# A change to a kernel

A Trainium2 kernel in Tile. Each change is traced through the code before it is run; then its result is given, and at the end why.

## The inputs

From the reference program:

~~~python
D_MODEL = 2048
BATCH = 1
SEQ = 512
DEPTH = 2
N_MIXERS = 2
GRID_W = 64
N_META = 16
NORM_EPS = 1e-6
ATTN_HEADS = 16
ATTN_KV_HEADS = 8
ATTN_GROUP = ATTN_HEADS // ATTN_KV_HEADS
ATTN_HEAD_DIM = 128
ATTN_WIDTH = ATTN_HEADS * ATTN_HEAD_DIM
ATTN_KV_WIDTH = ATTN_KV_HEADS * ATTN_HEAD_DIM
ATTN_IN = 2 * ATTN_WIDTH + 2 * ATTN_KV_WIDTH
Q_BLOCK = 128
ROPE_THETA = 10000.0
ROPE_AXIS_DIM = ATTN_HEAD_DIM // 2
GLA_HEADS = 4
GLA_KEY_DIM = D_MODEL // 2
GLA_VALUE_DIM = D_MODEL
GLA_HEAD_K = GLA_KEY_DIM // GLA_HEADS
GLA_HEAD_V = GLA_VALUE_DIM // GLA_HEADS
GLA_GATE_RANK = 16
GLA_GATE_NORMALIZER = 16.0
GLA_CHUNK = 64
GLA_IN = 2 * GLA_KEY_DIM + 2 * GLA_VALUE_DIM + 2 * GLA_GATE_RANK
N_ATTN_LAYERS = (DEPTH + 1) // 2
N_GLA_LAYERS = DEPTH // 2
kernel_name = "hybrid_attn_gla_interleaved_encoder"
_drawn_inputs = setup_inputs
def setup_inputs(seed: int = 0) -> dict:
    key = jax.random.key(seed)
    ks = jax.random.split(key, 13)
    f32 = jnp.float32
    nrm = lambda k, shape, scale: jax.random.normal(k, shape, f32) * scale
    return {
        "x": nrm(ks[0], (BATCH, SEQ, D_MODEL), 1.0),
        "meta_tokens": nrm(ks[1], (N_META, D_MODEL), 1.0),
        "pre_norm": 1.0 + nrm(ks[2], (DEPTH, D_MODEL), 0.02),
        "post_norm": 1.0 + nrm(ks[3], (DEPTH, D_MODEL), 0.02),
        "attn_w_in": nrm(ks[4], (N_ATTN_LAYERS, D_MODEL, ATTN_IN), D_MODEL ** -0.5),
        "attn_q_norm": 1.0 + nrm(ks[5], (N_ATTN_LAYERS, ATTN_HEAD_DIM), 0.02),
        "attn_k_norm": 1.0 + nrm(ks[6], (N_ATTN_LAYERS, ATTN_HEAD_DIM), 0.02),
        "attn_w_out": nrm(ks[7], (N_ATTN_LAYERS, ATTN_WIDTH, D_MODEL), ATTN_WIDTH ** -0.5),
        "gla_w_in": nrm(ks[8], (N_GLA_LAYERS, D_MODEL, GLA_IN), D_MODEL ** -0.5),
        "gla_gk_up": nrm(ks[9], (N_GLA_LAYERS, 2, GLA_GATE_RANK, GLA_KEY_DIM), GLA_GATE_RANK ** -0.5),
        "gla_gk_bias": nrm(ks[10], (N_GLA_LAYERS, 2, GLA_KEY_DIM), 0.1),
        "gla_o_norm": 1.0 + nrm(ks[11], (N_GLA_LAYERS, GLA_HEAD_V), 0.02),
        "gla_w_out": nrm(ks[12], (N_GLA_LAYERS, GLA_VALUE_DIM, D_MODEL), GLA_VALUE_DIM ** -0.5),
    }
def setup_inputs(seed=0):
    import zlib
    import numpy as np
    out = dict(_drawn_inputs(seed))
    spreads = {}
    factors = {'attn_k_norm': 2.782, 'gla_o_norm': 4.811}
    for name, (base, spread) in spreads.items():
        noise = np.random.default_rng([zlib.crc32(name.encode()), seed]).standard_normal(out[name].shape)
        drawn = base * np.exp(spread * noise) if base else spread * noise
        out[name] = __import__('jax').numpy.asarray(drawn.astype(out[name].dtype))
    for name, factor in factors.items():
        out[name] = (out[name] * factor).astype(out[name].dtype)
    return out
~~~

## The kernel

This version passes the check below. Parts that the changes do not touch are left out, as marked.

~~~python
import heapq
from itertools import chain
from contextlib import ExitStack
import concourse.bass as bass
import concourse.tile as tile
from concourse import bass_utils, mybir
from concourse.masks import make_identity
from concourse._compat import with_exitstack
F32 = mybir.dt.float32
F32R = mybir.dt.float32r
I32 = mybir.dt.int32
AF = mybir.ActivationFunctionType
ALU = mybir.AluOpType
AX = mybir.AxisListType
PSUM = bass.MemoryType.PSUM
DRAM = bass.MemoryType.DRAM
P = 128
D = 2048
KT = D // P
SEQ = 512
META = 16
T = SEQ + META
HALF = T // 2
EPS = 1e-6
HALVES = ((0, HALF), (HALF, T))
REAL = ((0, SEQ),)
HEADS = 16
KV = 8
# ... lines 29 to 35 stand in the diff
    def after(self, dt, fn):
        self.n += 1
        heapq.heappush(self.heap, (self.t + dt, self.n, fn))
    def pop(self):
        t, _, fn = heapq.heappop(self.heap)
        self.t = max(self.t, t)
        fn()
    def step(self, cost):
        end = self.t + cost
        while self.heap and self.heap[0][0] <= end:
            self.pop()
        self.t = max(self.t, end)
    def drive(self, gen):
        h = {"done": False}
        def go():
            try:
                dt = next(gen)
            except StopIteration:
                h["done"] = True
                return
            self.after(dt, go)
        self.after(0.0, go)
        return h
    def finish(self, *hs):
        while not all(h["done"] for h in hs):
# ... lines 61 to 66 left out
    ctx: ExitStack,
    tc: tile.TileContext,
    x, meta_tokens, pre_norm, post_norm, attn_w_in, attn_q_norm, attn_k_norm, attn_w_out,
    gla_w_in, gla_gk_up, gla_gk_bias, gla_o_norm, gla_w_out, rope_cos, rope_sin, out,
):
    nc = tc.nc
    V, A, G, PE = nc.vector, nc.scalar, nc.gpsimd, nc.tensor
    clk = Clock()
    def pool(stack, name, bufs=1, **kw):
        return stack.enter_context(tc.tile_pool(name=name, bufs=bufs, reuse_waits="tile", **kw))
    const = pool(ctx, "const")
    scratch = pool(ctx, "scratch", space=DRAM)
    upool = pool(ctx, "upool")
    wpool = pool(ctx, "wpool", 3)
    ps_p = pool(ctx, "ps_p", 3, space=PSUM)
# ... lines 82 to 88 stand in the diff
    with tc.high_priority():
        A.preload_act_table_set("natural_log_exp_and_others")
    ident = const.tile([P, P], F32, name="ident")
    make_identity(nc, ident)
    ones = const.tile([P, P], F32, name="ones")
    V.memset(ones, 1.0)
    ones_r = const.tile([P, P], F32R, name="ones_r")
    V.tensor_copy(ones_r, ones)
    cols = const.tile([P, P], F32, name="cols")
    def col(i):
        return cols[:, i:i + 1]
    PRE, POST, BIAS, ONORM, QN, KN = 0, 32, 64, 80, 84, 85
    uh = upool.tile([P, KT, T], F32R, name="uh")
    ul = upool.tile([P, KT, T], F32R, name="ul")
    def split(hi, lo, src):
        A.copy(hi, src)
        V.tensor_tensor(lo, src, hi.bitcast(F32), op=ALU.subtract)
    def rsqrt_inplace(t):
        A.activation(t, t, AF.Ln)
        A.activation(t, t, AF.Exp, scale=-0.5)
    def sigmoid(o, g):
        A.activation(o, g, AF.Exp, scale=-1.0)
        A.activation(o, o, AF.Ln, bias=1.0)
        A.activation(o, o, AF.Exp, scale=-1.0)
    def weights(src, ahead=AHEAD, queue=nc.sync, own=None):
        n = src.shape[-1]
        with tc.high_priority(ahead):
            raw = wpool.tile([P, 1024], F32, tag="wraw", name="wraw", bufs=2)
# ... lines 117 to 121 left out
    def three(ps, wh, wl, k, a, b, first, last):
        PE.matmul(ps, wh, uh[:, k, a:b], start=first, stop=False)
        PE.matmul(ps, wh, ul[:, k, a:b], start=False, stop=False)
        PE.matmul(ps, wl, uh[:, k, a:b], start=False, stop=last)
    def project(src, c0, parts, evac, last_k=None, ws=None):
        ws = ws or [weights(src[:, k0:k0 + 8, c0:c0 + P]) for k0 in (0, 8)]
        for a, b in parts:
            ps = ps_p.tile([P, 512], F32, tag="pp", name="pp")[:, :b - a]
            for k in range(KT):
                wh, wl = ws[k // 8]
                three(ps, wh[:, k % 8], wl[:, k % 8], k, a, b, k == 0, k == KT - 1)
                clk.step(3 * (b - a + 7) / 2400)
                if last_k and (a, b) == parts[-1]:
                    last_k(k)
            evac(ps, a, b)
    def group(srcs, accs, extra, ahead=AHEAD, halves=0, units=None):
        units = units or {}
        order = [(k, p) for p in (0, 1) for k in range(halves)] + [(k, None) for k in range(halves, KT)]
        for k, part in order:
# ... lines 141 to 145 left out
            for ps, i, off, a, b in accs:
                if part is not None and (a, b) != HALVES[part]:
# ... lines 148 to 152 left out
    T1, T3, T4, T2 = range(0, 4 * HALF, HALF)
    KH = KT // 2
    def combine(th, tl, xs, raw=None, n_raw=0, pace=2.4):
# ... lines 156 to 161 left out
        for k in range(KH):
            x = xs[k % len(xs)]
            u = [t[:, k:k + KH + 1:KH].bitcast(F32) for t in (uh, ul)]
            if k >= n_raw:
                V.tensor_tensor(x.rearrange("p (j t) -> p j t", j=2), *u, op=ALU.add)
            q = x.rearrange("p (j t) -> p j t", j=4)
            V.tensor_tensor(q[:, 0:2], q[:, 1::2], q[:, 0:2], op=ALU.subtract)
            V.tensor_tensor(q[:, 3], q[:, 3], q[:, 0], op=ALU.subtract)
            V.tensor_tensor(q[:, 2], q[:, 2], q[:, 3], op=ALU.subtract)
            split(th[:, k], tl[:, k], x)
            load(k + len(xs))
            yield pace
    def seven(src, c, ys, th, tl, free, ps_x):
        def quarter(t, i, j):
            with tc.high_priority(AHEAD + 200):
                nc.sync.dma_start(out=t.rearrange("p (k n) -> p k n", n=P),
                                  in_=src[:, j * KH:(j + 1) * KH, c + i * P:c + (i + 1) * P])
            return t
        def parts(raw):
            with tc.high_priority(AHEAD):
                hi = wpool.tile([P, 1024], F32R, tag="whi", name="whi")
                lo = wpool.tile([P, 1024], F32R, tag="wlo", name="wlo")
# ... lines 184 to 190 stand in the diff
                ps = ps_x.tile([P, 512], F32, tag="x", name="px")[:, :HALF]
            bh, bl = b
            for k in range(KH):
                PE.matmul(ps, w[0][:, k], bh[:, k], start=k == 0 and not more, stop=False, skip_group_check=more)
                PE.matmul(ps, w[0][:, k], bl[:, k], start=False, stop=False, skip_group_check=more)
                PE.matmul(ps, w[1][:, k], bh[:, k], start=False, stop=k == KH - 1,
                          skip_group_check=more)
                clk.step(3 * (HALF + 7) / 2400)
            return ps
        def add(o, ps, y):
            with tc.high_priority(AHEAD + 100):
                V.tensor_tensor(o, ps, y, op=ALU.add)
        def of_u(j, n):
            a, b = HALVES[n]
            return [t[:, j * KH:(j + 1) * KH, a:b] for t in (uh, ul)]
        def of_t(o):
            return [t[:, :, o:o + HALF] for t in (th, tl)]
        a11, a21, a22, s, a12, spare = free
        for t, i, j in ((a11, 0, 0), (a12, 0, 1), (a21, 1, 0), (a22, 1, 1)):
            quarter(t, i, j)
        y1, y2 = ys
        l, r = slice(0, HALF), slice(HALF, T)
        w1 = parts(a11)
        w6 = parts(a12)
        sums(s, a21, a22, ALU.add)
        sums(a21, a11, a21)
        sums(a11, s, a11)
        w2 = parts(a11)
        p1 = ps_p.tile([P, 512], F32, tag="pp", name="pp")[:, :HALF]
        product(w1, of_u(0, 0), p1)
        A.copy(y1[:, l], p1)
        add(y1[:, l], product(w6, of_u(1, 0)), y1[:, l])
        product(w2, of_t(T2), p1, True)
        A.copy(y1[:, r], p1)
        p5 = product(parts(s), of_t(T1))
        A.copy(y2[:, r], p5)
        sums(a11, a12, a11)
        product(parts(a21), of_t(T3), p1, True)
        add(y2[:, r], p1, y2[:, r])
        product(parts(a11), of_u(1, 1), p5, True)
        add(y1[:, r], p5, y1[:, r])
        product(parts(a22), of_t(T4), p1, True)
        A.copy(y2[:, l], p1)
        return [spare, a21, a12, a11, s, a22]
    w_in0 = attn_w_in[0].rearrange("(k p) n -> p k n", p=P)
# ... lines 236 to 238 left out
    TOK = [(t, t * P, P if t < 4 else META) for t in range(5)]
# ... lines 240 to 243 left out
    erow = c0.tile([P, T], F32, name="erow")
    rcol = c0.tile([P, 5], F32, name="rcol")
    def take(wcol):
        qws.append(qws.pop(0))
# ... lines 248 to 253 left out
    def rotate(qw, qs):
# ... lines 255 to 257 left out
        G.tensor_tensor(qw, qw, cos, op=ALU.mult)
        G.tensor_tensor(qs, qs, sin, op=ALU.mult)
        G.tensor_tensor(qw, qw, qs, op=ALU.add)
    def rope(qw, sq, outs, steps):
        rotate(qw, wk.tile([P, T], F32, tag="qs", name="qs"))
        sh = wk.tile([P, T], F32R, tag="sh", name="sh", bufs=1)
        sl = wk.tile([P, T], F32R, tag="sl", name="sl", bufs=1)
        split(sh, sl, sq)
        f = sq
        def sums(a, b):
# ... lines 268 to 270 left out
            with tc.high_priority(AHEAD):
                V.scalar_tensor_tensor(f[:, a:b], ps, 1.0 / P, erow[:, a:b], op0=ALU.mult, op1=ALU.add)
        def late():
# ... lines 274 to 277 left out
        for step, part in zip(steps, HALVES):
            clk.after(step, lambda part=part: sums(*part))
        clk.after(steps[2], late)
    def qk_tiles(p, n):
        kh, kl = [p.tile([P, T], F32R, name=f"k{w}{n}") for w in "hl"]
        qh, ql = [p.tile([P, 2 * T], F32R, name=f"q{w}{n}") for w in "hl"]
        outs = ([(kh, kl, 0, T)], [(qh[:, :T], ql[:, :T], 0, T)],
                [(qh[:, Q1:], ql[:, Q1:], 0, SEQ), (qh[:, T:Q1], ql[:, T:Q1], SEQ, T)])
        return (qh, ql, kh, kl), outs
    Q1 = T + META
    qws = [c0.tile([P, T], F32, name=f"qw{i}") for i in range(3)]
    vt = c0.tile([P, T], F32, name="vt")
# ... lines 290 to 293 left out
    ps_t = pool(st, "ps_t", 2, space=PSUM)
    rows = sp.tile([P, P], F32, name="rows")
    rows0 = sp.tile([KT, P], F32, name="rows0")
    G.memset(rows, 0.0)
    nc.sync.dma_start(out=rows0, in_=pre_norm[0].rearrange("(r p) -> r p", p=P))
    xt = sp.tile([P, 4, D], F32, name="xt")
    xm = sp.tile([META, D], F32, name="xm")
# ... lines 301 to 304 left out
    raw0, raw1 = [wpool.tile([P, 1024], F32, tag="wraw", name="wraw", bufs=2) for _ in range(2)]
    unit0 = {(i, 0): [wpool.tile([P, 1024], F32R, tag=t, name=t) for t in ("whi", "wlo")] for i in range(2)}
    def load_w(i, k, m, queue=nc.sync):
        raw, c, n = ((raw0, 2048, P), (raw1, 0, 256))[i]
        queue.dma_start(out=raw[:, k * n:(k + m) * n].rearrange("p (k n) -> p k n", n=n),
                        in_=w_in0[:, k:k + m, c:c + n])
    def split_w(i, k, m):
# ... lines 312 to 314 left out
        if i and k == 0:
            G.tensor_copy(hi, raw[:, c])
            G.tensor_tensor(lo, raw[:, c], hi.bitcast(F32), op=ALU.subtract)
# ... lines 318 to 329 left out
    warm = ps_t.tile([P, 512], F32, tag="t", name="warm")
    for _ in range(13):
        PE.matmul(warm[:, :P], ones_r, ones_r, start=True, stop=True)
    accs, banks = [], []
    for i, (si, off) in enumerate(((0, 0), (1, 0), (1, P))):
        for j, (a, b) in enumerate(HALVES):
# ... lines 336 to 341 left out
            accs.append((ps, si, off, a, b))
            banks.append((i, ps, a, b))
    with tc.high_priority():
        ct = accs[-1][0]
        PE.transpose(ct[:, :KT], rows0, ident[:KT, :KT])
        pre0 = sp.tile([P, KT], F32, name="pre0")
        A.copy(pre0, ct[:, :KT])
# ... lines 349 to 354 left out
    def meta():
        mt = ps_t.tile([P, 512], F32, tag="t", name="mt")[:, :KT * META].rearrange("p (k m) -> p k m", m=META)
        for k in range(KT):
            PE.transpose(mt[:, k], xm[:, k * P:(k + 1) * P], ident[:META, :META])
        h0m = sp.tile([P, KT, META], F32, name="h0m")
        V.tensor_copy(h0m, mt)
        nc.gpsimd.dma_start(out=h0_d[:, :, SEQ:].rearrange("k p m -> p k m"), in_=h0m)
        um = sp.tile([P, KT, META], F32, name="um")
        V.tensor_tensor(um, h0m, pre0.unsqueeze(2).broadcast_to([P, KT, META]), op=ALU.mult)
# ... lines 364 to 367 left out
    def start_k(k):
        pt = ps_t.tile([P, 512], F32, tag="t", name="pt")
        for t in range(4):
            PE.transpose(pt[:, t * P:(t + 1) * P], xs[t][:, k * P:(k + 1) * P], ident)
# ... lines 372 to 374 left out
        h0 = s2.tile([P, SEQ], F32, tag="h0", name="h0", bufs=6)
        A.copy(h0, pt)
        nc.gpsimd.dma_start(out=h0_d[k][:, :SEQ], in_=h0)
        if k >= 4 and todo:
            square(*todo.pop(0), pt)
        if k >= 8 and todo:
            square(*todo.pop(0), None)
    todo = [(q, t) for q in range(4) for t in range(5)]
    def square(q, t, pt):
        n, c = TOK[t][2], q * 512
        xq, total = xs[t][:, c:c + 512], ssq[:n, t, q:q + 1]
        if pt is not None:
            A.activation(pt[:n], xq, AF.Square, accum_out=total)
        else:
            junk = s2.tile([P, 512], F32, tag="junk", name="junk", bufs=1)[:n]
# ... lines 390 to 409 left out
    group([(w_in0, 2048, P), (w_in0, 0, 256)], accs, start, 0, halves=3,
          units={(i, 0): [t.rearrange("p (k n) -> p k n", n=n) for t in unit0[i, 0]] for i, n in ((0, P), (1, 256))})
    ct = ps_t.tile([P, 512], F32, tag="t", name="ct")
    PE.transpose(ct[:, :P], rows, ident)
    V.tensor_copy(cols, ct[:, :P])
    V.tensor_scalar(col(QN), col(QN), SCALE, None, op0=ALU.mult)
    for i, ps, a, b in banks:
        A.copy(qws[i][:, a:b], ps)
    V.reduce_sum(ss, ssq, axis=AX.X)
    V.tensor_scalar(ss, ss, 1.0 / D, EPS, op0=ALU.mult, op1=ALU.add)
    V.tensor_copy(rcol, ss)
    rsqrt_inplace(rcol)
    mrow = [ps_t.tile([P, 512], F32, tag="t", name="mrow") for _ in range(2)]
    for t, c, n in TOK:
        dg = s2.tile([P, P], F32, tag="dg", name="dg", bufs=5)
        V.tensor_scalar(dg, ident, ss[:, t:t + 1], None, op0=ALU.mult)
        PE.matmul(mrow[0][:, c:c + n] if t < 4 else mrow[1][:, :n], ones, dg[:, :n], start=True, stop=True)
    V.tensor_copy(rrow[:, :SEQ], mrow[0])
    V.tensor_copy(rrow[:, SEQ:], mrow[1][:, :META])
    V.tensor_scalar(erow, rrow, EPS, None, op0=ALU.mult)
# ... lines 430 to 436 left out
    th, tl = [ta.tile([P, KH, 4 * HALF], F32R, name=f"t0{w}") for w in "hl"]
    quarters = [ta.tile([P, 4 * HALF], F32, name=f"x0{i}") for i in range(4)]
    yp = pool(la, "yp0")
    fr = pool(la, "fr0")
    ps_t = pool(ps0, "ps_t0", 2, space=PSUM)
    ps_x = pool(la, "ps_x0", 3, space=PSUM)
    def first_group():
        for qw, w in zip(qws, (KN, QN, QN)):
# ... lines 445 to 447 left out
            for a, b in HALVES:
                parts = fr.tile([P, 2, HALF], F32R, tag="qs", name="shl")
                sh, sl = parts[:, 0], parts[:, 1]
                split(sh, sl, sq[:, a:b])
                yield 4.4
                ps = ps_t.tile([P, 512], F32, tag="t", name="ssq")[:, :HALF]
                PE.matmul(ps, ones_r, sh, start=True, stop=False)
                PE.matmul(ps, ones_r, sl, start=False, stop=True)
                V.scalar_tensor_tensor(sq[:, a:b], ps, 1.0 / P, erow[:, a:b], op0=ALU.mult, op1=ALU.add)
                yield 0.2
            rotate(qw, fr.tile([P, T], F32, tag="qs", name="qs"))
            rsqrt_inplace(sq)
            yield 9.4
            V.tensor_tensor(qw, qw, sq, op=ALU.mult)
            yield 0.4
    def y_tiles():
        return [yp.tile([P, T], F32, tag=f"y{i}", name=f"y{i}") for i in range(2)]
    built = clk.drive(combine(th, tl, quarters))
    for h in range(3):
        y = yp.tile([P, T], F32, tag=f"y{h % 2}", name="y")
        project(w_in0, 4096 + h * P, HALVES, lambda ps, a, b: A.copy(y[:, a:b], ps))
        nc.gpsimd.dma_start(out=g_d[h], in_=y)
        if h == 1:
# ... lines 471 to 485 stand in the diff
    ps_s = pool(ps0, "ps_s", space=PSUM)
    ps_o = pool(ps0, "ps_o", space=PSUM)
    wk = pool(l0, "wk0", 2)
    pk = pool(l0, "pk0")
    qks = [qk_tiles(pk, i) for i in range(2)]
    for qw, outs in zip(qws, qks[0][1]):
        for hi, lo, a, b in outs:
            split(hi, lo, qw[:, a:b])
# ... lines 494 to 513 stand in the diff
                PE.transpose(ps[:, t * P:(t + 1) * P], vt[:, t * P:(t + 1) * P], ident)
            for t in range(4):
                pst = ps[:, t * P:(t + 1) * P]
                A.activation(vh[:, t, :], pst, AF.Copy, scale=rcol[:, t:t + 1])
                V.scalar_tensor_tensor(vl[:, t, :], pst, rcol[:, t:t + 1], vh[:, t, :].bitcast(F32),
                                       op0=ALU.mult, op1=ALU.subtract)
            pm = ps_t.tile([P, 512], F32, tag="t", name="vpm")[:META, :P]
            PE.transpose(pm, vt[:, SEQ:T], ident)
            rm = rcol[:META, 4:5]
            A.activation(vm[0:META], pm, AF.Copy, scale=rm)
# ... lines 524 to 548 stand in the diff
            nc.gpsimd.dma_start(out=og_d[h], in_=og)
    def silu(gr):
        gs = wa.tile([P, T], F32, tag="gs", name="gs", bufs=2)
        sigmoid(gs, gr)
        G.tensor_tensor(gs, gs, gr, op=ALU.mult)
        return gs
    def gate(h, last_k=None):
        gr = wa.tile([P, T], F32, tag="gr", name="gr", bufs=2)
# ... lines 557 to 563 stand in the diff
            PE.matmul(s[:, i], ql, kh[:, a:b], start=False, stop=False)
            PE.matmul(s[:, i], qh, kl[:, a:b], start=False, stop=True)
        mx = wa.tile([P, 1], F32, tag="mx", name="mx")[:n]
        sm = wa.tile([P, 1], F32, tag="sm", name="sm")[:n]
        V.reduce_max(mx, s, axis=AX.XY, negate=True)
# ... lines 569 to 585 stand in the diff
            A.copy(pmt[:, c:c + m], pm[:, qc:qc + m])
            V.tensor_tensor(pmt[64:, c:c + m], pm[64:, qc:qc + m], pmt[64:, c:c + m].bitcast(F32), op=ALU.subtract)
    def p_tiles():
        ph = wa.tile([P, 4, 272], F32R, tag="ph", name="ph")
# ... lines 590 to 596 stand in the diff
        for t in range(4):
            PE.matmul(o, vh[:, t, :], ph[:, t, :n], start=(t == 0), stop=False)
# ... lines 599 to 644 stand in the diff
            nxt = qkv(g + 1)
# ... lines 646 to 652 stand in the diff
        if g + 1 < KV:
            clk.finish(att, stored)
            qk, vv = nxt
            held = o_sb
    clk.finish(stored)
    last_gs = [gate(14)]
    slots = qws + [vt] + [wk.tile([P, T], F32, tag=tag, name="ogr") for tag in ("qs", "sq")]
    NS = len(slots)
    def load_og(k):
        if k < 14:
            nc.sync.dma_start(out=slots[k % NS], in_=og_d[k])
    def reload(k):
        if k < 14:
            og = slots[k % NS]
        else:
            if k == 14:
                clk.finish(att)
            og = o_sb[k - 14]
# ... lines 671 to 676 left out
    last_gs.append(gate(15, lambda k: reload(k - 10) if 10 <= k < 10 + EARLY else None))
    accs0, banks0 = [], []
    for m in range(2):
        for j, (a, b) in enumerate(HALVES):
            ps = (ps_t.tile([P, 512], F32, tag="t", name="po") if m and j else
                  ps_p.tile([P, 512], F32, tag="pp", name="pp"))[:, :b - a]
            accs0.append((ps, 0, m * P, a, b))
            banks0.append((m, ps, a, b))
    group([(w_out0, 0, 256)], accs0, lambda k, _: reload(k) if k >= EARLY else None)
# ... lines 686 to 691 left out
    G.memset(ups.bitcast(F32), 0.0)
    la = ExitStack()
    yp = pool(la, "yp", 2)
    quarters = [yp.tile([P, 4 * HALF], F32, name=f"x{i}", bufs=1) for i in range(2)]
    acc = yp.tile([P, T], F32, name="acc", bufs=1)
    sx = ExitStack()
    xp = pool(sx, "xp")
    th, tl = [xp.tile([P, KH, 4 * HALF], F32R, name=f"s{w}") for w in "hl"]
    xs = quarters + [xp.tile([P, 4 * HALF], F32, name=f"xs{i}") for i in range(2)]
    def y_tile(i):
        return yp.tile([P, T], F32, tag=f"y{i}", name=f"y{i}")
    def outgoing(m, y, a, b):
        if m == 0:
            A.activation(acc[:, a:b], y[:, a:b], AF.Square)
        else:
            sq = xp.tile([P, T], F32, tag="sq", name="sq", bufs=2)[:, :b - a]
            A.activation(sq, y[:, a:b], AF.Square)
            G.tensor_tensor(acc[:, a:b], acc[:, a:b], sq, op=ALU.add)
        if b == T:
            nc.gpsimd.dma_start(out=y_d[m], in_=y)
    ys = [y_tile(i) for i in range(2)]
    for m, ps, a, b in banks0:
        A.copy(ys[m][:, a:b], ps)
        outgoing(m, ys[m], a, b)
    ps0.close()
    ps_x = pool(sx, "ps_x2", 4, space=PSUM)
    built = clk.drive(combine(th, tl, xs, og_d, 6, 3.0))
    for m in range(2, 5):
        y = y_tile(m % 2)
        def plain(ps, a, b):
            A.copy(y[:, a:b], ps)
            outgoing(m, y, a, b)
        project(w_out0, m * P, HALVES, plain)
    clk.finish(built)
    free = [wpool.tile([P, 1024], F32, tag="wraw", name="wraw", bufs=2) for _ in range(2)]
    free += [q[:, :1024] for q in xs]
    for m in range(5, KT - 3, 2):
        ys = [y_tile(i) for i in range(2)]
        free = seven(w_out0, m * P, ys, th, tl, free, ps_x)
        for i in range(2):
            outgoing(m + i, ys[i], 0, T)
# ... lines 733 to 735 left out
    t2 = pool(tr, "t2", 2)
    hs = [tp.tile([P, T], F32, name=f"h{k}") for k in range(KT)]
    for m in range(KT - 3):
        clk.after(6.0 + 1.25 * m, lambda m=m: nc.gpsimd.dma_start(out=hs[m], in_=y_d[m]))
# ... lines 740 to 743 left out
    G.memset(wl.bitcast(F32), 0.0)
    for d in range(2):
        split(wl[:, :, d * 32:d * 32 + 16], wl[:, :, 64 + d * 32:80 + d * 32], wr[:, :, d * 16:d * 16 + 16])
    for t in lrs:
        G.memset(t.bitcast(F32), 0.0)
    fold = tp.tile([P, 64], F32, name="fold")
    for r in (0, 64):
        V.tensor_copy(fold[r:r + 64], ident[r:r + 64, r:r + 64])
    def squares(m, ps, a, b):
        A.copy(hs[m][:, a:b], ps)
        sq = t2.tile([P, HALF], F32, tag="sq", name="sq")
        A.activation(sq, ps, AF.Square)
        if m < KT - 1:
            G.tensor_tensor(acc[:, a:b], acc[:, a:b], sq, op=ALU.add)
        return sq
    ps_g = pool(tr, "ps_g1", space=PSUM)
    ps_t = pool(tr, "ps_t1", space=PSUM)
    def mean_rsqrt(row, parts, a, b):
        ps = ps_t.tile([P, 512], F32, tag="t", name="ssq")[:, :b - a]
        for i, p in enumerate(parts):
            PE.matmul(ps, ones, p, start=(i == 0), stop=(i == len(parts) - 1))
        V.tensor_scalar(row[:, a:b], ps, 1.0 / D, EPS, op0=ALU.mult, op1=ALU.add)
        rsqrt_inplace(row[:, a:b])
    rings = [q[:, i * HALF:(i + 1) * HALF] for q in quarters for i in range(4)]
    def ring():
        rings.append(rings.pop(0))
        return rings[-1]
    def residual(k, a, b):
# ... lines 772 to 775 left out
        V.tensor_tensor(h, h, h0, op=ALU.add)
        A.activation(hi, h, AF.Copy, scale=col(PRE + KT + k))
        V.scalar_tensor_tensor(ul[:, k, a:b], h, col(PRE + KT + k), hi.bitcast(F32), op0=ALU.mult, op1=ALU.subtract)
    accs1, banks1 = [], []
    for i in range(2):
        for a, b in HALVES:
            ps = ps_g.tile([P, 512], F32, name=f"g{i}{a}")[:, :b - a]
            accs1.append((ps, 0, i * P, a, b))
            banks1.append((i, ps, a, b))
    plr = [(ps_p.tile([P, 512], F32, tag="pp", name="plr")[:, :b - a], a, b) for a, b in HALVES]
    def low_products():
        for k, part in behind:
            for ps, a, b in plr[slice(None) if part is None else slice(part, part + 1)]:
# ... lines 789 to 792 left out
    def low_rank(k, part):
        ahead(1)
        low_products()
        behind.append((k, part))
        if part != 0 and k % 4 == 3:
            for i, t in enumerate((2, 3, 4)):
                clk.after(1.2 + 0.8 * i, lambda t=t: token_major(k - 3, t))
    s1 = tp.tile([P, 5, 4], F32, name="s1")
    V.memset(s1, 1.0)
    def token_major(k, t):
        _, c, n = TOK[t]
        turn[0] += 1
        ps = (ps_p.tile([P, 512], F32, tag="pp", name="ht") if turn[0] % 2 and spare[0] else
              ps_t.tile([P, 512], F32, tag="t", name="ht"))[:n]
        for j in range(4):
            PE.transpose(ps[:, j * P:(j + 1) * P], hs[k + j][:, c:c + n], ident)
        hb = t2.tile([P, 512], F32, tag="hb", name="hb", bufs=4)[:n]
        A.activation(hb, ps, AF.Square, accum_out=s1[:n, t, k // 4:k // 4 + 1])
        if t < 4:
            A.copy(hb, ps)
            nc.gpsimd.dma_start(out=h1_d[t][:, k * P:(k + 4) * P], in_=hb)
    turn, spare = [0], [True]
    def evac(ps, a, b):
        sq = squares(m, ps, a, b)
        if m == KT - 1:
            if a == 0:
                clk.after(3.5, lambda: mean_rsqrt(r0, [acc[:, a:b], sq], a, b))
                clk.after(5.0, lambda: side.append(clk.drive(residuals())))
            else:
                clk.after(3.2, lambda: mean_rsqrt(r0, [acc[:, a:b], sq], a, b))
    TAIL, NB = 3, 10
    side = []
    tasks = [(k, a, b) for a, b in HALVES for k in range(KT)]
    def ahead(n):
        for _ in range(n):
            if tasks:
                residual(*tasks.pop(0))
    def residuals():
        for k in range(KT):
            ahead(1)
            yield 0.6
            if k % 4 == 3:
                for t in range(2):
                    clk.after(3.2 + t, lambda k=k, t=t: token_major(k - 3, t))
            yield 0.6
    own = [None] * 3 + [[tp.tile([P, 1024], F32R, name=f"own{i}{w}") for w in "hl"] for i in range(3)]
    kept = {}
    for part in HALVES:
        for m in range(KT - TAIL, KT):
# ... lines 842 to 844 left out
            project(w_out0, m * P, (part,), evac, ws=kept[m])
# ... lines 846 to 849 left out
    def y_tiles():
        return [yp.tile([P, T], F32, tag=f"y{i}", name=f"y{i}") for i in range(2)]
    ys = y_tiles()
    for i, ps, a, b in banks1:
        A.copy(ys[i][:, a:b], ps)
    lt = r0
    def second_norm():
        V.reduce_sum(r1col, s1, axis=AX.X)
        V.tensor_scalar(r1col, r1col, 1.0 / D, EPS, op0=ALU.mult, op1=ALU.add)
        rsqrt_inplace(r1col)
        rows4 = ps_t.tile([P, 512], F32, tag="t", name="mrow")
        for t, c, n in TOK:
            dg = ring()[:, :P]
            V.tensor_scalar(dg, ident, r1col[:, t:t + 1], None, op0=ALU.mult)
            ps = rows4[:, c:c + n] if t < 4 else ps_p.tile([P, 512], F32, tag="pp", name="mrow")[:, :n]
            PE.matmul(ps, ones, dg[:, :n], start=True, stop=True)
        A.copy(r1row[:, :SEQ], rows4)
        A.copy(r1row[:, SEQ:], ps)
        for ps, a, b in plr:
            V.tensor_tensor(lt[:, a:b], ps, r1row[:, a:b], op=ALU.mult)
    def to_dram(n, c, scale, parts):
        y = yp.tile([P, T], F32, tag=f"y{n % 2}", name="y")
# ... lines 872 to 875 left out
        project(w_in1, c, parts, evac)
    clk.after(5.0, second_norm)
    to_dram(0, 1024, 1.0, HALVES)
    for a, b in HALVES:
        ps = ps_t.tile([P, 512], F32, tag="t", name="lrf")[:64, :b - a]
        PE.matmul(ps, fold, lt[:, a:b], start=True, stop=True)
        for d in range(2):
            pd, t = ps[d * 32:d * 32 + 16], lrs[d]
            A.copy(t[0:16, a:b], pd)
            A.copy(t[32:48, a:b], pd)
# ... lines 886 to 890 left out
    ps_x = pool(la, "ps_x1", 3, space=PSUM)
    th, tl = [ta.tile([P, KH, 4 * HALF], F32R, name=f"t{w}") for w in "hl"]
    quarters += [ta.tile([P, 4 * HALF], F32, name=f"x{i}") for i in range(2, 4)]
    def up_rows(h, ur):
        ur = ur.rearrange("p (d n) -> p d n", d=2)
        nc.sync.dma_start(out=ur, in_=gla_gk_up[0, :, :, h * 256:(h + 1) * 256].rearrange("d r n -> r d n"))
        yield 4.0
        A.copy(ups[0:16], ur)
        A.copy(ups[64:80], ur)
        V.tensor_tensor(ups[32:48], ur, ups[0:16].bitcast(F32), op=ALU.subtract)
    def token_rows(ys, vc):
        c = slice(vc * P, (vc + 2) * P)
        for ts in ((0, 1), (2, 3), (4,)):
            yield 3.2
            ps = ps_v.tile([P, 512], F32, tag="v", name="vps")
            for n, t in enumerate(ts):
                _, a, m = TOK[t]
                for i in range(2):
                    PE.transpose(ps[:m, (2 * n + i) * P:(2 * n + i + 1) * P], ys[i][:, a:a + m], ident)
            for n, t in enumerate(ts):
                m = TOK[t][2]
                st = sa.tile([P, 256], F32, tag="st", name="st", bufs=4)[:m]
                A.activation(st, ps[:m, n * 256:(n + 1) * 256], AF.Copy, scale=r1col[:m, t:t + 1])
                nc.gpsimd.dma_start(out=v_d[t][:m, c], in_=st)
    built = clk.drive(combine(th, tl, quarters))
    clk.drive(up_rows(0, sa.tile([16, SEQ], F32, name="ur", bufs=1)))
    clk.drive(token_rows(ys, 0))
    to_dram(1, 1024 + P, 1.0, HALVES)
# ... lines 919 to 921 left out
    free = [wpool.tile([P, 1024], F32, tag="wraw", name="wraw", bufs=2) for _ in range(2)]
    free += [q[:, :1024] for q in quarters]
    for vc in range(2, 14, 2):
        ys = y_tiles()
        free = seven(w_in1, 2048 + vc * P, ys, th, tl, free, ps_x)
        clk.drive(token_rows(ys, vc))
# ... lines 928 to 939 left out
    G.affine_select(out=mask_f, in_=ones, pattern=[[1, P]], compare_op=ALU.is_ge, fill=0.0, base=0, channel_multiplier=-1)
    G.affine_select(out=mask_b, in_=ones, pattern=[[-1, P]], compare_op=ALU.is_gt, fill=0.0, base=0, channel_multiplier=1)
# ... lines 942 to 948 left out
    for t in am + [vm]:
        G.memset(t.bitcast(F32), 0.0)
# ... lines 951 to 956 left out
    gs = cg.tile([P, 4, SEQ], F32, name="gs")
# ... lines 958 to 961 left out
    def gates(h):
        if h:
            yield from up_rows(h, g2.tile([P, SEQ], F32, tag="gr", name="ur", bufs=1)[:16])
        yield 2.0
        one = ones[:, 0:1].broadcast_to([P, SEQ])
        for d in range(2):
            parts = HALVES if d == 0 else REAL
            n = T if d == 0 else SEQ
            for i in range(2):
                z = g2.tile([P, T], F32, tag="vt" if h == d == 0 else "z", name="z", bufs=1)[:, :n]
                e = g2.tile([P, T], F32, tag="e", name="e", bufs=1)[:, :n]
                for a, b in parts:
                    ps = ps_m.tile([P, 512], F32, tag="m", name="pz")[:, :b - a]
                    PE.matmul(ps, ups[:, d, i * P:(i + 1) * P], lrs[d][:, a:b], start=True, stop=True)
                    A.activation(z[:, a:b], ps, AF.Identity, bias=col(BIAS + d * 8 + h * 2 + i))
                    yield 1.8 if h else 2.5
                A.activation(e, z, AF.Abs)
                A.activation(e, e, AF.Exp, scale=-1.0)
                A.activation(e, e, AF.Ln, bias=1.0)
                V.scalar_tensor_tensor(z, z, 0.0, e, op0=ALU.min, op1=ALU.subtract)
                if d == 0:
                    V.tensor_tensor_scan(bf[:, i, :SEQ], one, z[:, :SEQ], 0.0, op0=ALU.mult, op1=ALU.add)
                    V.tensor_tensor_scan(bf[:, i, SEQ:], one[:, :META], z[:, SEQ:], 0.0, op0=ALU.mult, op1=ALU.add)
                else:
                    V.tensor_tensor_scan(bb[:, i, 1:], one[:, 1:], z[:, :SEQ - 1], 0.0, op0=ALU.mult, op1=ALU.add)
                yield 2.0
# ... lines 988 to 993 left out
    def decayed(src, b, cc, j, sgn, c, n, what):
        full = {"q": 256, "k": P, "km": META}[what]
        e = g2.tile([P, 2, full], F32, tag=f"e{what}", name=f"e{what}", bufs=3 if what == "q" else 2)[:, :, :n]
        if cc is None:
            A.activation(e, b[:, :, c:c + n], AF.Exp, scale=sgn / 16.0)
        else:
            for i in range(2):
                A.activation(e[:, i], b[:, i, c:c + n], AF.Exp, scale=sgn / 16.0,
                             bias=cc[:, i, j, 1:2] if sgn > 0 else cc[:, i, j, 0:1])
# ... lines 1003 to 1012 left out
    def scores(h, slot):
        kf = kfs[h % 2]
        todo = []
        for half in range(2):
            i0 = half * 256
            todo.append((half, "m", 4, i0, 256, True))
            for j in range(4):
                f, b = i0 + 256 > j * P, (j + 1) * P > i0
                lo_i = max(i0, j * P)
                if f:
                    todo.append((half, "f", j, lo_i, i0 + 256 - lo_i, not b))
                if b:
                    todo.append((half, "b", j, i0, min(i0 + 256, (j + 1) * P) - i0, True))
        prev, pend = None, {}
        for item in todo + [None]:
            if item is not None:
                half, d, j, c, n, last = item
                if d == "m":
                    made = (decayed(kf, bf, cf, 4, -1.0, SEQ, META, "km"), decayed(qf, bf, None, 4, 1.0, c, n, "q"))
                    yield 1.5
# ... lines 1033 to 1036 left out
            yield slot / 2
            if prev is not None:
                (half_, d_, j_, c_, n_, last_), (kk, qq) = prev
                if d_ == "m":
                    ps = ps_s.tile([P, 512], F32, tag="s", name="sm")[:META, :256]
                    matmuls(ps, kk, qq)
                    A.copy(am[half_][0:META], ps)
                    A.copy(am[half_][32:32 + META], ps)
                    V.tensor_tensor(am[half_][64:64 + META], ps, am[half_][0:META].bitcast(F32), op=ALU.subtract)
                else:
                    ps = ps_s.tile([P, 512], F32, tag="s", name="ss")[:, c_ - 256 * half_:c_ - 256 * half_ + n_]
                    matmuls(ps, kk, qq)
                    pend[d_] = ps
                    if last_:
                        f, b = pend.pop("f", None), pend.pop("b", None)
                        src = f if b is None else b
                        if f is not None and b is not None:
                            at = g2.tile([P, 256], F32, tag="at", name="at", bufs=1)
                            if j_ * P == 256 * half_:
                                A.copy(at, f)
                                V.copy_predicated(at[:, :P], mask_b.bitcast(I32), b)
                            else:
                                A.copy(at, b)
# ... lines 1060 to 1062 left out
            yield slot / 2
            prev = (item, made) if item is not None else None
    def outputs(h, slot):
        for half in range(2):
            i0 = half * 256
            ogs = [g2.tile([P, 2, 256], F32, tag="eq", name="og", bufs=3) for _ in range(2)]
            acc = g2.tile([P, 512], F32, tag="acc", name="acc", bufs=1)
            for d2 in range(2):
                o = ps_o.tile([P, 2, 256], F32, tag="o", name="o")
                for dd in range(2):
# ... lines 1073 to 1078 left out
                    if dd == 0:
                        yield slot / 2
# ... lines 1081 to 1083 left out
                else:
                    sq = g2.tile([P, T], F32, tag="e", name="sq", bufs=1)[:, :512]
                    A.activation(sq, of, AF.Square)
                    V.tensor_tensor(acc, acc, sq, op=ALU.add)
                V.tensor_tensor(ogs[d2], o, gs[:, 2 * d2:2 * d2 + 2, i0:i0 + 256], op=ALU.mult)
# ... lines 1089 to 1104 left out
    def value_tile(h, i):
        vt = g2.tile([P, T], F32, tag="vt", name="vt", bufs=1)
        project(w_in1, 2048 + h * 512 + i * P, HALVES, lambda ps, a, b: A.copy(vt[:, a:b], ps))
        dv = slice(i * P, (i + 1) * P)
        def late():
# ... lines 1110 to 1117 left out
        def later():
            pm = ps_m.tile([P, 512], F32, tag="m", name="vpm")[:META, :P]
# ... lines 1120 to 1127 left out
    def load_v(h):
# ... lines 1129 to 1133 left out
        for t in range(0, 5, ts):
            m = TOK[t][2]
            vt = g2.tile([P, T], F32, tag="vt", name="vt", bufs=1)
            if t < 4:
                vt = vt[:, :512].rearrange("p (t n) -> p t n", t=ts)
                nc.gpsimd.dma_start(out=vt, in_=v_d[t:t + ts, :, c].rearrange("t p n -> p t n"))
            else:
                vt = vt[:m, :n]
# ... lines 1142 to 1189 left out
    have, done = [False] * G_HEADS, [False] * G_HEADS
    sc = clk.drive(heads())
    for h in range(G_HEADS):
# ... lines 1193 to 1206 left out
        for i in range(1 if h == 1 else 0, 4):
            if h == G_HEADS - 1 and i == 3:
                clk.finish(sc)
                slots1 = [kf[:, i, :SEQ] for kf in kfs for i in range(2)] + [qf[:, 0], qf[:, 1]]
                slots1.append(g2.tile([P, T], F32, tag="z", name="ogr", bufs=1)[:, :SEQ])
                slots1.append(g2.tile([P, T], F32, tag="vt", name="ogr", bufs=1)[:, :SEQ])
# ... lines 1213 to 1242 left out
    banks.append(ps_s.tile([P, 512], F32, tag="s", name="pf"))
# ... lines 1244 to 1258 left out
        A.activation(junk, ps, AF.Square, accum_out=ss[:, t, n:n + 1])
# ... lines 1260 to 1265 left out
        A.activation(r, r, AF.Ln, scale=1.0 / D, bias=eps)
        A.activation(r, r, AF.Exp, scale=-0.5)
# ... lines 1268 to 1271 left out
    for t, ps in enumerate(banks):
# ... lines 1273 to 1284 left out
def _rope_tables():
    import numpy as np
    pos = np.arange(SEQ)
    inv = np.float32(10000.0) ** (-np.arange(0, 64, 2, dtype=np.float32) / np.float32(64))
# ... lines 1289 to 1294 left out
def kernel(**inputs):
# ... lines 1296 to 1304 left out
    for name, a in given:
        arrays[f"in_{name}_dram"] = a
        args.append(nc.dram_tensor(f"in_{name}_dram", a.shape, _mybir.dt.from_np(a.dtype), kind="ExternalInput").ap())
    for i, (shape, dtype) in enumerate(_OUTS):
        dt = _mybir.dt.from_np(_np.dtype(dtype))
        args.append(nc.dram_tensor(f"out_{i}_dram", shape, dt, kind="ExternalOutput").ap())
# ... lines 1311 to 1314 left out
~~~

## The check

Each version is built for the chip and then run in the instruction-level simulator with its race detector on. The run must end, and the outputs must be finite and agree with the reference within bounds. A version can fail by a data race, a semaphore race, a deadlock, NaN or inf, wrong values, a read of memory that it has not written, or a refusal by the build. The simulator fills memory that was never written with NaN and refuses most reads of bytes that still belong to an earlier tile. Tile gives a tile its slot at its first write; tiles of one tag take their slots in the order in which the code first writes them, while other ready work may be reordered; a deadlock over slots is found when the kernel is built. The race detector takes semaphore waits and drains, with what follows from them, as order. Queue order serves between TensorE's matmuls and transposes, except in the row-tile case below; on another engine it does not order a compute instruction's write after an earlier compute instruction's read, whatever the distance. It also counts as data races, when nothing orders them, two engines on one PSUM bank and 32-partition quadrant, reads included; two matmuls from different row tiles of one tiling mode into one bank and quadrant; and two Pool instructions in which different Q7 cores both read or both write the same 16 partitions, the cores being counted from each operand's start partition. A wait on an engine's compute instruction covers its earlier compute instructions. Most reads of SBUF or PSUM bytes last written under another tensor's name are refused, padding included.

## Change 1, to the kernel above

~~~diff
--- before.py
+++ after.py
@@ -29,7 +29,7 @@
 G_HEADS = 4
 SCALE = 128 ** -0.5
 AHEAD = 400
-SLOTS = (3.6, 3.4, 3.8, 3.8, 3.8, 3.8, 3.8, 3.5)
+SLOTS = (2.9,) * 7 + (3.2,)
 class Clock:
     def __init__(self):
         self.t, self.n, self.heap = 0.0, 0, []
@@ -82,7 +82,8 @@
     h0_d = scratch.tile([KT, P, T], F32, name="h0_d")
     og_d = scratch.tile([KT, P, T], F32, name="og_d")
     h1_d = scratch.tile([4, P, D], F32, name="h1_d")
-    g_d = scratch.tile([13, P, T], F32, name="g_d")
+    g_d = scratch.tile([21, P, T], F32, name="g_d")
+    r_d = scratch.tile([KV, 2, T], F32, name="r_d")
     kq_d = scratch.tile([4, P, T], F32, name="kq_d")
     v_d = scratch.tile([5, P, D], F32, name="v_d")
     y_d = scratch.tile([13, P, T], F32, name="y_d")
@@ -184,7 +185,7 @@
                 split(hi, lo, raw)
             return [t.rearrange("p (k n) -> p k n", n=P) for t in (hi, lo)]
         def sums(o, a, b, op=ALU.subtract):
-            with tc.high_priority(AHEAD):
+            with tc.high_priority(90):
                 V.tensor_tensor(o, a, b, op=op)
         def product(w, b, ps=None, more=False):
             if ps is None:
@@ -471,15 +472,18 @@
             nc.gpsimd.dma_start(out=cos, in_=rope_cos)
             nc.gpsimd.dma_start(out=sin, in_=rope_sin)
     project(w_in0, 3072, HALVES, lambda ps, a, b: A.copy(vt[:, a:b], ps))
+    y = yp.tile([P, T], F32, tag="y1", name="y")
+    project(w_in0, 3072 + P, HALVES, lambda ps, a, b: A.copy(y[:, a:b], ps))
+    nc.gpsimd.dma_start(out=g_d[14], in_=y)
     clk.finish(built)
     free = [wpool.tile([P, 1024], F32, tag="wraw", name="wraw", bufs=2) for _ in range(2)]
     free += [q[:, :1024] for q in quarters]
     first = clk.drive(first_group())
-    for h in range(3, 13, 2):
+    for c, n in [(4096 + h * P, h) for h in range(3, 13, 2)] + [(3072 + g * P, 13 + g) for g in (2, 4, 6)]:
         ys = y_tiles()
-        free = seven(w_in0, 4096 + h * P, ys, th, tl, free, ps_x)
+        free = seven(w_in0, c, ys, th, tl, free, ps_x)
         for i in range(2):
-            nc.gpsimd.dma_start(out=g_d[h + i], in_=ys[i])
+            nc.gpsimd.dma_start(out=g_d[n + i], in_=ys[i])
     clk.finish(first)
     clk.flush()
     la.close()
@@ -494,20 +498,25 @@
     pb = pool(l0, "pb0")
     wa = pool(l0, "wa0", 2)
     NP = 3
-    REP = 80
-    pn_bufs = [pb.tile([P, T + 96], F32, name=f"pn{i}") for i in range(NP)]
+    REP = 96
+    pn_bufs = [pb.tile([P, SEQ + 96], F32, name=f"pn{i}") for i in range(NP)]
     for t in pn_bufs:
         G.memset(t, 0.0)
     vm_bufs = [pb.tile([REP, P], F32R, name=f"vm{i}") for i in range(2)]
     for t in vm_bufs:
         G.memset(t.bitcast(F32), 0.0)
+    sel = qks[0][0][2][:REP, :P]
+    def make_sel():
+        pick = erow[:REP, :1]
+        V.tensor_tensor(pick, ident[:REP, META:META + 1], ident[:REP, 64 + META:65 + META], op=ALU.add)
+        V.tensor_scalar(sel, ones[:REP], pick, None, op0=ALU.mult)
     n_pn = [0]
     def values(g):
         vh = wa.tile([P, 4, P], F32R, tag="vh", name="vh")
         vl = wa.tile([P, 4, P], F32R, tag="vl", name="vl")
         vm = vm_bufs[g % 2]
         if g:
-            project(w_in0, 3072 + g * P, HALVES, lambda ps, a, b: A.copy(vt[:, a:b], ps))
+            clk.after(4.0, lambda: nc.sync.dma_start(out=vt, in_=g_d[13 + g]))
         def late():
             ps = ps_t.tile([P, 512], F32, tag="t", name="vps")
             for t in range(4):
@@ -524,25 +533,40 @@
             A.activation(vm[64:64 + META], pm, AF.Copy, scale=rm)
             V.scalar_tensor_tensor(vm[32:32 + META], pm, rm, vm[0:META].bitcast(F32),
                                    op0=ALU.mult, op1=ALU.subtract)
-        clk.after(1.2 if g else 2.0, late)
+        clk.after(13.0 if g else 2.0, late)
         return vh, vl, vm
     def qkv(g):
         qk, outs = qks[g % 2]
-        vv = values(g) if g == 1 else None
+        vv = values(g)
         for i, c in enumerate((2048 + g * P, 2 * g * P, (2 * g + 1) * P)):
             qw, sq, evac = take(col(KN if i == 0 else QN))
             project(w_in0, c, HALVES, evac)
             rope(qw, sq, outs[i], (4.0, 8.8, 9.8))
-        return qk, vv or values(g)
+        return qk, vv
+    def inverse(h):
+        rb = wa.tile([P, T], F32, tag="rb", name="rb", bufs=1)
+        nc.sync.dma_start(out=rb, in_=r_d[h // 2, h % 2:h % 2 + 1, :].broadcast_to([P, T]))
+        return rb
+    def divided(gs, rb):
+        by = gs[:, :SEQ].rearrange("p (t q) -> p t q", t=4)
+        G.tensor_tensor(by, by, rb[:, :SEQ].rearrange("p (q t) -> p t q", t=4), op=ALU.mult)
+        G.tensor_tensor(gs[:, SEQ:], gs[:, SEQ:], rb[:, SEQ:], op=ALU.mult)
+    def inverses(g, rs):
+        nc.sync.dma_start(out=r_d[g, :, :SEQ].rearrange("a (p t) -> p a t", t=4),
+                          in_=rs[:, :8].rearrange("p (a t) -> p a t", a=2))
+        for a in range(2):
+            nc.sync.dma_start(out=r_d[g, a, SEQ:].unsqueeze(1), in_=rs[a * META:(a + 1) * META, 8:9])
     def stored_gates(hs, held):
         grs = [wa.tile([P, T], F32, tag="gr", name="gr") for _ in hs]
         for gr, h in zip(grs, hs):
             nc.sync.dma_start(out=gr, in_=g_d[h])
         yield 6.0
         for gr, h in zip(grs, hs):
+            rb = inverse(h)
             yield 5.0
             V.tensor_tensor(gr, gr, rrow, op=ALU.mult)
             gs = silu(gr)
+            divided(gs, rb)
             yield 4.0
             og = held[h % 2]
             V.tensor_tensor(og, og, gs, op=ALU.mult)
@@ -557,7 +581,7 @@
         project(w_in0, 4096 + h * P, HALVES,
                 lambda ps, a, b: V.tensor_tensor(gr[:, a:b], ps, rrow[:, a:b], op=ALU.mult), last_k)
         return silu(gr)
-    def softmax(n, qh, ql, kh, kl):
+    def softmax(n, qh, ql, kh, kl, inv):
         s = ps_s.tile([P, 2, 512], F32, tag="s", name="s")[:n, :, :HALF]
         for i, (a, b) in enumerate(HALVES):
             PE.matmul(s[:, i], qh, kh[:, a:b], start=True, stop=False)
@@ -569,17 +593,19 @@
         pn = pn_bufs[n_pn[0] % NP][:n]
         n_pn[0] += 1
         A.activation(pn[:, :T].rearrange("p (a b) -> p a b", a=2), s, AF.Exp, bias=mx, accum_out=sm)
-        V.reciprocal(sm, sm)
-        V.tensor_scalar(pn[:, :SEQ], pn[:, :SEQ], sm, None, op0=ALU.mult)
-        V.tensor_scalar(pn[:, T:].rearrange("p (r m) -> p r m", r=3)[:, :, :META],
-                        pn[:, SEQ:T].unsqueeze(1).broadcast_to([n, 3, META]), sm, None, op0=ALU.mult)
+        tail = pn[:, SEQ:].rearrange("p (r m) -> p r m", r=3)
+        A.activation(tail[:, 1:, :META], s[:, 1, HALF - META:].unsqueeze(1).broadcast_to([n, 2, META]), AF.Exp, bias=mx)
+        if inv is None:
+            V.reciprocal(tail[:, ::2, META], sm.broadcast_to([n, 2]))
+        else:
+            V.reciprocal(inv[:n], sm)
         return pn
     def transposed(pn, n, puts):
         pt = ps_t.tile([P, 512], F32, tag="t", name="pT").rearrange("p (t q) -> p t q", t=4)
         for t in range(4):
             PE.transpose(pt[:, t, :n], pn[:, t * P:(t + 1) * P], ident[:n, :n])
         pm = ps_t.tile([P, 512], F32, tag="t", name="pTm")[:REP]
-        PE.transpose(pm[:, :n], pn[:, T:T + REP], ident[:n, :n])
+        PE.transpose(pm[:, :n], pn[:, SEQ:], ident[:n, :n])
         for (ph, pl, pmt), qc, c, m in puts:
             A.copy(ph[:, :, c:c + m], pt[:, :, qc:qc + m])
             V.tensor_tensor(pl[:, :, c:c + m], pt[:, :, qc:qc + m], ph[:, :, c:c + m].bitcast(F32), op=ALU.subtract)
@@ -590,7 +616,7 @@
         pl = wa.tile([P, 4, 272], F32R, tag="pl", name="pl")
         pmt = wa.tile([REP, 272], F32R, tag="pmt", name="pmt")
         return ph, pl, pmt
-    def weighted(pts, c, n, vv, o_sb):
+    def weighted(pts, c, n, vv, o_sb, divide):
         ph, pl, pmt = pts
         vh, vl, vm = vv
         o = ps_o.tile([P, 512], F32, tag="o", name="o")[:, :n]
@@ -599,46 +625,58 @@
             PE.matmul(o, vh[:, t, :], pl[:, t, :n], start=False, stop=False)
             PE.matmul(o, vl[:, t, :], ph[:, t, :n], start=False, stop=False)
         PE.matmul(o, vm, pmt[:, :n], start=False, stop=True)
-        A.copy(o_sb[:, c:c + n], o)
-    def attention(qk, vv, o_sb, slot):
+        if not divide:
+            A.copy(o_sb[:, c:c + n], o)
+            return
+        sums = ps_t.tile([P, 512], F32, tag="t", name="sums")[:, :n]
+        PE.matmul(sums, sel, pmt[:, :n], start=True, stop=True)
+        A.copy(o_sb[:, c:c + n], sums)
+        V.tensor_tensor(o_sb[:, c:c + n], o, o_sb[:, c:c + n], op=ALU.mult)
+    def attention(g, qk, vv, o_sb, slot):
         qh, ql, kh, kl = qk
         q0 = (0, Q1)
-        todo = []
-        for a in range(2):
-            pts = [None]
-            todo += [(P, q0[a] + t * P, [(pts, 0, t * P, P)], [(pts, 0, 256, a)] if t else [], t == 0)
-                     for t in range(2)]
-        late = [[None], [None]]
-        todo.append((2 * META, SEQ, [(late[a], a * META, 256, META) for a in range(2)], [], True))
-        for a in range(2):
-            todo += [(P, q0[a] + 256 + t * P, [(late[a], 0, t * P, P)], [(late[a], 256, 272, a)] if t else [], False)
-                     for t in range(2)]
+        last = g == KV - 1
+        rs = None if last else wa.tile([P, 9], F32, tag="rs", name="rs")
+        early, late = [[[None], [None]] for _ in range(2)]
+        def tile_of(a, t):
+            cell, end = (late, 272) if t > 1 else (early, 256)
+            t2 = t % 2
+            done = t2 and not (t > 1 and a == 0)
+            return (P, q0[a] + t * P, [(cell[a], 0, t2 * P, P)], [(cell[a], end - 256, end, a)] if done else [],
+                    [] if t2 else [cell[a]], a * 4 + t)
+        todo = [tile_of(0, t) for t in range(4)]
+        todo.append((2 * META, SEQ, [(late[a], a * META, 256, META) for a in range(2)], [(late[0], 256, 272, 0)],
+                     [late[1]], 8))
+        first = tile_of(1, 2)
+        todo += [first[:4] + ([],) + first[5:], tile_of(1, 3), tile_of(1, 0), tile_of(1, 1)]
         prev = None
         for item in todo + [None]:
             if item is not None:
-                n, c, puts, ends, fresh = item
-                pn = softmax(n, qh[:, c:c + n], ql[:, c:c + n], kh, kl)
+                n, c, puts, ends, fresh, i = item
+                pn = softmax(n, qh[:, c:c + n], ql[:, c:c + n], kh, kl, None if last else rs[:, i:i + 1])
             yield slot / 2
             if prev is not None:
-                n_, _, puts_, ends_, fresh_ = prev[0]
-                if fresh_:
-                    for cell, *_ in puts_:
-                        cell[0] = p_tiles()
+                n_, _, puts_, ends_, fresh_, _ = prev[0]
+                for cell in fresh_:
+                    cell[0] = p_tiles()
                 transposed(prev[1], n_, [(cell[0], qc, cc, m) for cell, qc, cc, m in puts_])
                 for cell, cc, m, a in ends_:
-                    clk.after(slot * 1.1, lambda cell=cell, cc=cc, m=m, a=a: weighted(cell[0], cc, m, vv, o_sb[a]))
+                    clk.after(slot * 1.1, lambda cell=cell, cc=cc, m=m, a=a:
+                              weighted(cell[0], cc, m, vv, o_sb[a], last))
             yield slot / 2
             prev = (item, pn) if item is not None else None
-        yield 0.0
+        if not last:
+            inverses(g, rs)
+        yield slot * 0.65
     def o_tiles():
         return [wa.tile([P, T], F32, tag="o", name="o_sb", bufs=4) for _ in range(2)]
     qk, vv = qks[0][0], values(0)
     held = None
     for g in range(KV):
         o_sb = o_tiles()
-        att = attention(qk, vv, o_sb, SLOTS[g])
-        lead = iter({0: [3.0], 1: [6.0]}.get(g, []))
-        att = clk.drive(chain(lead, att))
+        if g == KV - 1:
+            clk.after(10.5, make_sel)
+        att = clk.drive(chain(iter([3.0]), attention(g, qk, vv, o_sb, SLOTS[g])))
         gates = [] if g == 0 else [2 * g - 2, 2 * g - 1]
         stored = clk.drive(stored_gates([h for h in gates if h < 13], held))
         if g + 1 < KV:
@@ -646,7 +684,9 @@
         for h in gates:
             if h < 13:
                 continue
+            rb = inverse(h)
             gs = gate(h)
+            divided(gs, rb)
             og = held[h % 2]
             V.tensor_tensor(og, og, gs, op=ALU.mult)
             nc.gpsimd.dma_start(out=og_d[h], in_=og)
~~~

### Trace

1. The diff, hunk by hunk.
   - `SLOTS` becomes seven of 2.9 and one of 3.2.
   - `g_d` grows to 21 rows. A DRAM tile `r_d` [8, 2, 528] appears.
   - `sums` in `seven` takes priority 90.
   - Value columns of groups 1 to 7 are projected early into `g_d[14..20]`.
   - `pn_bufs` is [P, 608], `REP` is 96, and `sel` aliases `qks[0]`'s `kh`. `make_sel` overwrites `erow[:96, :1]`.
   - `values` loads `vt` from `g_d[13 + g]`, and `late` moves to 13.0. `qkv` calls `values` first.
   - `inverse`, `divided` and `inverses` carry the softmax divisor through `r_d`, with tags `rb` (bufs=1) and `rs`.
   - `softmax` no longer divides. `transposed` reads `pn[:, SEQ:]`.
   - `weighted` gains a dividing branch. `attention` rebuilds its item list through `tile_of`.
   - The stored gates and gate 13 multiply by the inverse.

2. Stored values. Is each `g_d` row written before its load? The lone projection of column 3072 + P fills `g_d[14]`. The loop adds (3072 + g*P, 13 + g) for g = 2, 4, 6, so `g_d[n + i]` fills 15/16, 17/18 and 19/20. Group 1 reads 14, group 4 reads 17 and group 7 reads 20. All exist, and 20 is the last of 21 rows. This closes.

3. The load into `vt`. In `qkv(g)`, `values` issues the DMA at 4.0 and reads in `late` at 13.0. The earlier `late` reads `vt` before this write in program order, so Tile's dependency tracking orders the two. The trace order is write, then read, which closes it.

4. The tail of `pn`. Its 96 columns split into r = 3 by m = 32. `pn[:, :T]` fills SEQ to SEQ+15, which is row 0 of the tail. The second activation fills SEQ+32..47 and SEQ+64..79. In the last group `tail[:, ::2, META]` fills SEQ+16 and SEQ+80. The rest is zero from `G.memset(t, 0.0)`. After the transpose, rows 0, 32 and 64 hold the meta weights, which match `vm` rows 0..15, 32..47 and 64..79. Rows 16 and 80 meet zeros in `vm`. ScalarE and VectorE read `s` from PSUM and write SBUF, which the Trainium skill's PSUM page permits. The copies agree with the matmul.

5. `sel`. `pick` is 1 at partitions 16 and 80, so `sel` selects the high and low halves of the inverse. It overwrites `kh` of `qks[0]`, whose last readers are group 6's score matmuls; group 7 uses `qks[1]`. The clobbered `erow` is still needed by `qkv(7)`'s rope events. Those come at 4.0 and 8.8 after a projection that ended no later than the start of group 7, and `make_sel` comes at 10.5. The first `weighted` of group 7 comes near 3.0 + 2*3.2 + 1.6 + 3.5 = 14.5. So the write stands between the two uses.

6. `r_d`. `rs` column `a*4+t` holds query t*128+p of head a, and the DMA puts it at p*4+t. `divided` reads `rb` as "(q t)" with t=4, the same mapping. Column 8 carries 32 rows, 16 per head, which go to SEQ onward. The items give i = 0, 1, 2, 3, 8, 6, 7, 4, 5, so all nine columns are written before `inverses`. Layout and order hold.

7. Could `rb` with one slot lock in group 7? `inverse(13)` is traced first and `inverse(12)` at 6.0, so the second waits for `divided` of head 13. That needs gate 13's projection, whose two weight loads are traced before `rb(12)`. The projection takes about 32*3*271/2400 = 10.84 in clock units, and the `divided` of head 12 comes at 11.0. Head 13 depends on nothing of head 12 that waits for `rb(12)`, so there is no cycle.

8. Do the weighted calls cover all of `o_sb`? The line is `cell, end = (late, 272) if t > 1 else (early, 256)`, with the end tuple `(cell[a], end - 256, end, a)`. It is unpacked as `cell, cc, m, a` and passed to `weighted(cell[0], cc, m, ...)`, which writes `o_sb[:, c:c + n]`.
   - a = 0, t = 1: end 256, so c = 0 and n = 256. Columns 0..255 are written.
   - a = 0, t = 3: `done` is false. Item 8 carries `(late[0], 256, 272, 0)`, so columns 256..527 are written. Head 0 is complete.
   - a = 1, t = 3: `done` is true and end is 272, so c = 272 - 256 = 16 and n = 272. Columns 16..287 are written.
   - a = 1, t = 1: c = 0, n = 256. Columns 0..255 are overwritten.

9. The even head's explicit tuple puts the same kind of late tile at 256. The odd head's late part holds queries 256..511 and the meta tokens, yet goes to 16. Does any other line fill columns 288..527 of `o_sb[1]`? The printed writers of `o_sb` are the copies and the multiply in `weighted`, all over `c:c + n`. `o_tiles` allocates without a memset. So 288..527 stay unwritten in every group, and 256..287 hold the wrong queries.

10. The first reader. In group 1, `stored_gates` for h = 1 takes `held[1]` and runs `V.tensor_tensor(og, og, gs, op=ALU.mult)` over all 528 columns. The slot is one of four of tag "o", in a pool opened after `la.close()`. The bytes of 288..527 are therefore never written or left by an earlier tile. No schedule changes this.

11. Remaining places. `weighted` is traced 1.1 slots after `transposed`, and the generator lasts 1.15 slots after it, so `finish` covers it. The last tiles' cells are made in `fresh_` before use: item 8 makes `late[1]`, and the first of head 1 then has an empty list. SBUF grows by 2112 bytes for `rb` and 128 for two padded `rs` slots, less 192 from `pn_bufs`; the total cannot be formed from the printed lines.

12. The certain fault is the start column of the odd head's late block: 16 in place of 256. It leaves 240 columns of `o_sb[1]` unwritten, and they are read whole in group 1's gating, before any output could be compared. The misplaced columns would also give wrong values, but they come after. The forecast is a refused read of memory not written by this tile.

Verdict before the run: it reads memory that it has not written, or goes out of bounds (chance of passing: 3 in 100).

### Result

The version read memory that it had not written, or went out of bounds.

~~~text
RuntimeError: Attempt to read data for sbuf tensor o_sb_3267 (id: 275) accessed memory that's potentially conflicting with
  - t0l_751 (line 438, id: 78)
~~~

## Trying a fix

Steps 8 to 10 found this fault. The refused tile `o_sb_3267` is an `o_sb` whose unwritten columns still lie over `t0l_751`, the closed pool's low T tile. `end - 256` serves as start and `end` as width, so the late block needs its own start, 256.

~~~diff
--- before.py
+++ after.py
@@ -640,8 +640,8 @@
         early, late = [[[None], [None]] for _ in range(2)]
         def tile_of(a, t):
-            cell, end = (late, 272) if t > 1 else (early, 256)
+            cell, start, width = (late, 256, 272) if t > 1 else (early, 0, 256)
             t2 = t % 2
             done = t2 and not (t > 1 and a == 0)
-            return (P, q0[a] + t * P, [(cell[a], 0, t2 * P, P)], [(cell[a], end - 256, end, a)] if done else [],
+            return (P, q0[a] + t * P, [(cell[a], 0, t2 * P, P)], [(cell[a], start, width, a)] if done else [],
                     [] if t2 else [cell[a]], a * 4 + t)
         todo = [tile_of(0, t) for t in range(4)]
~~~

Each head now gets two blocks, columns 0 to 255 and 256 to 527, so all 528 columns of both `o_sb` tiles are written before the gating reads them. No tile, instruction or byte is added. What remains is whatever the first refusal hid: the `r_d` round trip and the `sel` product in the last group. Their indices and order agree on recount, so a pass is likely. Chance of passing: 85 in 100.

The patched version passed the check.

The run confirms that the start was the only fault the check found, and the single `rb` slot, the `r_d` round trip and `sel` passed with it; the patched version was not run on a chip. The patch cures the fault, adds no order and gives up nothing of the change. That `t0l_751` belonged to a "closed pool" is likely only, since the line that opens its pool is left out.

## Why change 1 failed

The rule, from the check, is that a tile's bytes count as its own only once written, and most reads of bytes still belonging to an earlier tile are refused. Before the change, literal ends `(pts, 0, 256, a)` and `(late[a], 256, 272, a)` covered both heads. By the code a chip would be harmed too: stale bytes would enter 240 columns of every odd head that groups 0 to 6 compute.

The trace in hindsight. The forecast was right, by the right cause. Steps 8 to 10 decided it, and they hold.

Step 9's list of writers leaves out the gating multiply, which writes all of `og`; it reads those columns first, so the finding stands. Columns 256..287 hold the wrong queries in either order of the calls. That columns 16..255 do not rests on order: the late call of the odd head is traced before the early one, so columns 16..255 are rewritten with the right queries, as step 8's "overwritten" shows.

The patched version passes with the same `vt` load, `sel` and `erow` reuse, `r_d` layout and single `rb` slot, so the check found no fault in what steps 3, 5, 6 and 7 examined. Step 11's space total rested on left-out lines; the build did get past it.

To carry over. When a tuple that carries a destination start and length is rebuilt from one formula, compute both for every block and check that their union covers the tile its later reader spans.
